# A change to a kernel

A Trainium2 kernel in raw Bass. Each change is traced through the code before it is run; then its result is given, and at the end why.

## The inputs

From the reference program:

~~~python
D_MODEL = 1024
BATCH = 1
SEQ = 256
DEPTH = 1
N_HEADS_ATTN = 8
HEAD_DIM = 64
D_ATTN = N_HEADS_ATTN * HEAD_DIM
Q_BLOCK = 128
D_SSM = D_MODEL // 2
SSM_GROUP = 16
N_SSM_GROUPS = D_SSM // SSM_GROUP
SSM_STATE = 64
DT_MIN = 1e-3
DT_MAX = 1e-1
N_EXPERT_GROUPS = 4
EXPERTS_PER_GROUP = 8
N_EXPERTS = N_EXPERT_GROUPS * EXPERTS_PER_GROUP
TOP_K = 2
D_EXPERT = D_MODEL // 4
D_IN_PROJ = 3 * D_ATTN + N_HEADS_ATTN + D_SSM + 2 * D_MODEL
EPS = 1e-6
NEG_INF = -1e30
DEPTH_2 = 2
N_MIXERS = 2
MEM_LEN = 256
MEM_HEADS = 4
MEM_WIDTH = MEM_HEADS * HEAD_DIM
MIX_WIDTH = D_MODEL - MEM_WIDTH
CONV_WIDTH = 31
MOBA_HEADS = MIX_WIDTH // HEAD_DIM
MOBA_BLOCK = 256
MOBA_TOPK = 3
Q_CHUNK = 64
N_GROUPS = 4
EXPERT_TOPK = 2
D_EXPERT_2 = 512
LN_EPS = 1e-5
DEEPNORM_ALPHA = (2 * DEPTH_2) ** 0.25
DEEPNORM_BETA = (8 * DEPTH_2) ** -0.25
N_CONV_LAYERS = (DEPTH_2 + 1) // 2
N_MOBA_LAYERS = DEPTH_2 // 2
_drawn_inputs = setup_inputs
def setup_inputs(seed=0):
    out = dict(first_inputs(seed))
    for name, value in second_inputs(seed + 1).items():
        if name != "x":
            out[name + "_2"] = value
    return out
def setup_inputs(seed=0):
    import zlib
    import numpy as np
    out = dict(_drawn_inputs(seed))
    spreads = {}
    factors = {'norm_mix_g': 3.116,
     'q_norm_g': 8.0,
     'k_norm_g': 5.363,
     'ssm_A_re': 64.0,
     'ssm_B_re': 3.074,
     'ssm_C_re': 2.871,
     'b_router_group': 12.714,
     'b_router_expert': 14.719,
     'conv_dw_b_2': 5.36,
     'conv_ln_g_2': 74.06,
     'conv_ln_b_2': 71.112,
     'b_rg_2': 7.703,
     'b_re_2': 21.683,
     'norm_ffn_g': 3.304}
    for name, (base, spread) in spreads.items():
        noise = np.random.default_rng([zlib.crc32(name.encode()), seed]).standard_normal(out[name].shape)
        drawn = base * np.exp(spread * noise) if base else spread * noise
        out[name] = __import__('jax').numpy.asarray(drawn.astype(out[name].dtype))
    for name, factor in factors.items():
        out[name] = (out[name] * factor).astype(out[name].dtype)
    return out
~~~

## The kernel

This version passes the check below. Parts that the changes do not touch are left out, as marked.

~~~python
from contextlib import ExitStack
import numpy as np
import concourse.bass as bass
from concourse import mybir
ALU = mybir.AluOpType
ACT = mybir.ActivationFunctionType
AX = mybir.AxisListType
F32 = mybir.dt.float32
I32 = mybir.dt.int32
P = 128
D = 1024
KD = D // P
T = 256
TH = T // P
HD = 64
NE, NG, EPG = 32, 4, 8
# ... lines 17 to 24 left out
NIDS = T + CAPS["e2"]
BLOCK = 32
NJ = 16
NQ = 4
HALF_T = 128
LEVELS = 7
SIGMOID_AT = 4
POOL_LEVELS = 4
KEYS_AT, VALUES_AT = 2, 3
TAPS = 31
# ... lines 35 to 41 stand in the diff
SLOT = 4096
NSLOT = 6
NBUF = 4
NBUF1 = 2
# ... lines 46 to 51 left out
VEC = {}
_n = 0
for _name, _w in (("mix_g", KD), ("qg", 1), ("kg", 1), ("a_re", NJ), ("a_im", NJ), ("log_dt", NJ),
                  ("d_skip", NQ), ("dw_b", MT), ("ln_g", MT), ("ln_b", MT), ("dw_w", MT * TAPS),
# ... lines 56 to 69 left out
def _build(ctx, nc, ins, out):
    def sb(name, shape, dt=F32):
        return ctx.enter_context(nc.sbuf_tensor(name, shape, dt))
    sems = {}
    def flag(name):
        if name not in sems:
            sems[name] = ctx.enter_context(nc.semaphore(name))
        return sems[name]
    space = sb("space", [P, NSLOT * SLOT + 15360])
# ... lines 79 to 81 left out
    x_sb = sb("x_sb", [P, TH, D])
    xT = sb("xT", [P, KD, T])
# ... lines 84 to 87 left out
    ones_row = sb("ones", [P, 2 * P])
    ones = ones_row[:, 0:P]
    before = sb("before", [P, P])
# ... lines 91 to 93 left out
    vec = sb("vec", [P, NVEC])
# ... lines 95 to 101 left out
    small = sb("small", [P, 256])
# ... lines 103 to 107 left out
    def at(off, *dims):
        n = int(np.prod(dims))
        a = arena[:, off:off + n]
        if len(dims) == 1:
            return a
        names = "abcd"[:len(dims)]
        return a.rearrange(f"p ({' '.join(names)}) -> p {' '.join(names)}",
                           **{c: d for c, d in zip(names[:-1], dims[:-1])})
    V = lambda name: vec[:, VEC[name][0]:VEC[name][1]]
    gates = at(0, 16, T)
    h_tok = at(0, TH, D)
# ... lines 119 to 121 left out
    mixedT = at(4096, KD, T)
# ... lines 123 to 128 left out
    yg = at(13312, NQ, T)
    ya = at(14336, 4, T)
    powers = ring[:, 3, :].rearrange("p (c j t) -> p c j t", c=2, j=NJ)
    b_rows = ring[:, 4, 0:1024].rearrange("p (c q s) -> p c q s", c=2, q=NQ)
# ... lines 133 to 152 stand in the diff
    qT3m = at(6144, 2, T)
    xh = at(0, TH, D)
    S = at(2048, 2, TH, P)
    S_half = at(12544, 256).bitcast(mybir.dt.bfloat16).rearrange("p (a h c) -> p a h c", a=2, h=TH)
    hi_mid = xT[:, :, :].rearrange("p k t -> p (k t)").bitcast(mybir.dt.bfloat16).rearrange("p (n h d) -> p n h d", n=2, h=TH)
# ... lines 158 to 161 left out
    xg = at(3328, 2, KD, P)
    sg = at(5376, 512)
    hT = at(5888, 4, P)
    og = at(6400, D)
# ... lines 166 to 208 left out
    rest = (og, tiles["e2"][3][:, 1, :, :].rearrange("p k c -> p (k c)"))
# ... lines 210 to 223 left out
    psum = ctx.enter_context(nc.psum_tensor("psum", [P, 8, 512], F32))
    bank_full = [flag(f"bank_full{b}") for b in range(8)]
    bank_free = [flag(f"bank_free{b}") for b in range(8)]
    plan, uses = {}, [0] * 8
    def use(name, bank):
        plan[name] = (bank, uses[bank])
        uses[bank] += 1
    turn = [0]
    def use2(*name):
        use(name, turn[0] % 2)
        turn[0] += 1
# ... lines 235 to 252 left out
        for th in range(TH):
            use2(w, th)
    use2("f")
    for th in range(TH):
        use2("v", th)
    for w in ("qT", "kT"):
        for th in range(TH):
# ... lines 260 to 271 left out
    for n in range(4):
        use2("res1", n)
    before_rank = {}
    def plan_moe(name):
        for n in range(4):
            use((name + "xT", n), (4, 5, 2, 3)[n] if name == "e3" else 2 + n)
        use((name + "logits",), 6)
        use((name + "count",), 6)
        before_rank[name] = uses[7]
        use((name + "rank",), 7)
    plan_moe("e1")
    before_moe = {"e1": list(uses)}
    use(("memk",), 5)
    use(("memv",), 6)
# ... lines 286 to 297 stand in the diff
    before_moe["e2"] = list(uses)
    plan_turn("x3T", 4)
    use2("qm3")
    for th in range(TH):
        use2("mv1", th)
    for n in range(3):
        use2("mq", n)
    plan_attention("at3m", 4)
    for n in range(3):
        use2("mk", n)
    for th in range(TH):
        use2("mv0", th)
    plan_attention("at3", 12)
    for n in range(4):
        use(("res3", n), (0, 1, 2, 3)[n])
    plan_moe("e3")
    before_moe["e3"] = list(uses)
    def open_bank(pe, *name):
        b, m = plan[name]
        if m:
            pe.wait_ge(bank_free[b], m)
        return b
    def close_bank(ins, *name):
        ins.then_inc(bank_full[plan[name][0]], 1)
    def full(eng, *name):
        b, m = plan[name]
        eng.wait_ge(bank_full[b], m + 1)
        return psum[:, b, :]
    def read_out(ins, *name):
        ins.then_inc(bank_free[plan[name][0]], 1)
    def evacuated(eng, *name):
        b, m = plan[name]
        eng.wait_ge(bank_free[b], m + 1)
# ... lines 331 to 345 left out
    for part, (names, width) in enumerate(zip(STREAM, (3, NSLOT, NSLOT))):
# ... lines 347 to 363 left out
    def load_chunk(sp, c):
        s, _, prior = where[c]
# ... lines 366 to 372 left out
    def chunk(pe, c, inner):
        s, before_, _ = where[c]
        pe.wait_ge(loaded[2 * s], 16 * (before_ + 1))
        return ring[:, s, :].rearrange("p (k n) -> p k n", n=inner)
# ... lines 377 to 390 left out
        return [e + n for n in ("_sel", "_gd", "_d21", "_split") + (() if e == "e1" else ("_rest0", "_rest1", "_parts")) + ("_items",) + (("_tap_col",) if e == "e1" else ())]
    def normed(ln, e):
        return [ln + "_var0", e + "_tok0", ln + "_var1", e + "_tok1a", e + "_tok"]
# ... lines 394 to 400 stand in the diff
        + [f"conv_gate{n}" for n in range(MT)] + ["conv_std", "ln21_std0", "ln21_std1", "e2_ge", "e2_p2", "e2_hi", "gain_T", "e2_mid0", "e2_mid1", "ln22_std0", "x3_0", "ln22_std1", "x3_1",
                                                  "ln31_std0", "ln31_std1", "e3_ge", "e3_p2", "e3_hi", "e3_mid0", "e3_mid1", "ln32_std0", "ln32_std1"],
        "pool": ["ident", "c_zeros", "masks", "alpha_id", "no_sum", "powers_low", "tap_id", "tap_w", "spans"]}
# ... lines 404 to 409 left out
    def after(eng, who, name):
        eng.wait_ge(finished[who], milestones[who].index(name) + 1)
# ... lines 412 to 431 left out
    def _(sp):
        for th in range(TH):
            sp.dma_start(x_sb[:, th, :], ins["x"][th * P:(th + 1) * P, :]).then_inc(flag(f"x_loaded{th}"), 16)
# ... lines 435 to 438 left out
        for jj in range(4):
            r = slice(32 * jj, 32 * jj + 32)
            for c_ in range(2):
                own = ins["b_blk"][c_].rearrange("p (q j) s -> p q j s", q=NQ)[r, :, jj, :]
                sp.dma_start(b_rows[r, c_, :, :], own).then_inc(flag("b_loaded"), 16)
# ... lines 444 to 519 left out
        for th, name in enumerate(("x_final0", "x_final")):
            after(sp, "vec", name)
            sp.dma_start(out[th * P:(th + 1) * P, :], x_sb[:, th, :]).then_inc(flag("stored"), 16)
        sp.wait_ge(flag("stored"), 32)
    @block.gpsimd
    def _(po):
        made = flag("pool_made")
        n = [0]
        def step(ins_):
            n[0] += 1
            ins_.then_inc(made, 1)
            po.wait_ge(made, n[0])
        step(po.memset(ident[:, :], 0.0))
        step(po.affine_select(out=ident[:, :], in_=ident[:, :], compare_op=ALU.not_equal, fill=1.0, base=0,
                              pattern=[[-1, P]], channel_multiplier=1))
# ... lines 535 to 549 left out
        step(po.affine_select(out=before[:, :], in_=before[:, :], compare_op=ALU.is_gt, fill=0.0, base=0,
                              pattern=[[1, P]], channel_multiplier=-1))
        step(po.iota(col_id[:, :], pattern=[[1, NIDS]], base=0, channel_multiplier=0,
                     allow_small_or_imprecise_dtypes=True))
        for c0, first, width in ((0, 2 * BLOCK, BLOCK), (BLOCK, 3 * BLOCK, BLOCK), (2 * BLOCK, 0, 2 * BLOCK)):
# ... lines 555 to 570 left out
        for k in range(POOL_LEVELS):
# ... lines 572 to 579 left out
            step(po.tensor_tensor(pw[:, 0, :, Lk:2 * Lk], t1, t2, ALU.subtract))
# ... lines 581 to 584 left out
        step(po.memset(tap_id[:, :], 0.0))
        for g in range(STACK):
            step(po.affine_select(out=tap_id[:, :], in_=tap_id[:, :], compare_op=ALU.not_equal, fill=1.0, base=-g * BLOCK,
                                  pattern=[[-1, BLOCK]], channel_multiplier=1))
# ... lines 589 to 604 stand in the diff
        mm = pe.matmul
        for name in per_step:
            pe.sem_inc(flag("moe_" + name), SEED)
        for s in used:
            pe.sem_inc(s, SEED)
        for e in ("e1", "e2", "e3"):
            pe.sem_inc(flag(e + "_ovf_pe"), OVF_PE)
        def turn_to_T(name, src, ready=None, which=range(4)):
            for n in which:
# ... lines 614 to 616 left out
                if name in ("x2T", "x3T"):
                    after(pe, ("vec", "act")[kk], f"{name[0:2]}_{th}")
# ... lines 619 to 625 left out
        def to_T(w, cols, name, rhs, K=KD):
            b = open_bank(pe, *name)
            for n, c in enumerate(cols):
                for k in range(K):
                    last = mm(psum[:, b, n * T:(n + 1) * T], w[:, k, c * P:(c + 1) * P], rhs[:, k, :],
                              start=(k == 0), stop=(k == K - 1))
            close_bank(last, *name)
        def to_tok(w, c0, c1, name, th, lhs, k0=0, K=KD, start=True, stop=True, close=True):
            b = open_bank(pe, *name) if start else plan[name][0]
            for k in range(K):
                last = mm(psum[:, b, 0:c1 - c0], lhs[:, k0 + k, th * P:(th + 1) * P], w[:, k, c0:c1],
                          start=(start and k == 0), stop=(stop and k == K - 1))
# ... lines 638 to 644 stand in the diff
                if n < heads:
                    p, th, W = attention_unit(n, causal)
                    banks = [open_bank(pe, name, "score", n, j) for j in range(2)]
                    for j, b in enumerate(banks):
                        r = slice(j * HD, (j + 1) * HD)
                        last = mm(psum[:, b, 0:W], qT[r, p, th * P:(th + 1) * P], kT(p)[r, 0:W], start=True, stop=not forget)
                        if not forget:
                            close_bank(last, name, "score", n, j)
                    if forget:
                        for j, b in enumerate(banks):
# ... lines 655 to 661 stand in the diff
                    p, th, W = attention_unit(m, causal)
                    evacuated(pe, name, "pt", m)
                    b = open_bank(pe, name, "pv", p) if th == 0 else plan[(name, "pv", p)][0]
                    for s in range(W // P):
                        for j in range(2):
                            last = mm(psum[j * HD:(j + 1) * HD, b, th * P:(th + 1) * P], v(s, 2 * p + j),
                                      PT_buf[:, m % 2, j, s * P:(s + 1) * P], start=(s == 0), stop=(s == W // P - 1))
                    if th:
                        close_bank(last, name, "pv", p)
                m = n - LAG
                if 0 <= m < heads:
                    p, th, W = attention_unit(m, causal)
                    b = open_bank(pe, name, "pt", m)
                    attn_wait(pe, name, "probs", m + 1)
                    for j in range(2):
                        for s in range(W // P):
                            last = pe.transpose(psum[:, b, j * T + s * P:j * T + (s + 1) * P],
                                                P_buf[:, buf(m) + j, s * P:(s + 1) * P], ident[:, :])
                    close_bank(last, name, "pt", m)
            for _ in between:
                pass
        def to_T_steps(w, cols, name, rhs, K=KD, at_once=1):
            b = open_bank(pe, *name)
            for n, c in enumerate(cols):
                for k in range(K):
                    last = mm(psum[:, b, n * T:(n + 1) * T], w[:, k, c * P:(c + 1) * P], rhs[:, k, :],
                              start=(k == 0), stop=(k == K - 1))
                    if (n, k) == (len(cols) - 1, K - 1):
                        close_bank(last, *name)
                    if k % at_once == at_once - 1:
                        yield
        def first_tokens(e, tok):
            turn_to_T(e + "xT", tok, (e + "_tok0", None), range(2))
        def residual(name, chunks, lhs, e, tok):
            w = [chunk(pe, c, D) for c in chunks]
            for n in range(4):
                th, hf = n // 2, n % 2
# ... lines 699 to 713 left out
        def moe(e, tok):
# ... lines 715 to 758 left out
            def gather_parts(par, half):
# ... lines 760 to 762 left out
                for k in range(4):
                    cols = slice((4 * half + k) * P, (4 * half + k + 1) * P)
# ... lines 765 to 769 left out
            if e == "e2":
                pe.wait_ge(flag("gain_rows"), 16)
                pe.transpose(psum[:, 5, 0:2 * KD], gain_rows[:, :], ident[0:2 * KD, 0:2 * KD]).then_inc(flag("gain_turned"), 1)
# ... lines 773 to 944 left out
        for th in range(TH):
# ... lines 946 to 1000 left out
        last = mm(psum[0:8, b, 0:T], brow[0:1, 0:8], ones_row[0:1, :], start=False, stop=True)
# ... lines 1002 to 1016 left out
        for th in range(TH):
# ... lines 1018 to 1047 left out
        attention("at1", 8, qT1, lambda p: kT1[:, p, :], lambda s, h: v_tok[:, s, h * HD:(h + 1) * HD], True, True,
                  between=glu_and_ssm())
        for p in range(4):
            evacuated(pe, "at1", "pv", p)
        w = chunk(pe, "pa", D)
        for n in range(4):
            to_T(w, (2 * n, 2 * n + 1), ("pa", n), ya, K=4)
        residual("res1", ("wo0", "wo1"), mixedT, "e1", xh)
        moe("e1", xh)
        turn_to_T("x2T", x_sb)
        wait_T("x2T")
        w = chunk(pe, "c3", 512)
# ... lines 1060 to 1115 stand in the diff
        w = chunk(pe, "m4", 512)
        to_T(w, (2, 3), ("qm3",), xT)
        for th in range(TH):
            to_tok(w, 0, 256, ("mv1", th), th, xT)
        w = chunk(pe, "m0", 512)
        to_T(w, (0, 1), ("mq", 0), xT)
        evacuated(pe, "qm3")
        def more_projections():
            yield from to_T_steps(chunk(pe, "m0", 512), (2, 3), ("mq", 1), xT)
            yield from to_T_steps(chunk(pe, "m1", 512), (0, 1), ("mq", 2), xT)
        attention("at3m", 4, qT3m, lambda p: mem_k[:, p, :], lambda s, h: mem_v[:, s, h * HD:(h + 1) * HD], False,
                  between=more_projections())
        w = chunk(pe, "m1", 512)
        to_T(w, (2, 3), ("mk", 0), xT)
# ... lines 1130 to 1133 left out
        for th in range(TH):
# ... lines 1135 to 1138 left out
        for th in range(TH):
# ... lines 1140 to 1142 left out
        def project_out(n, k, started):
            th, hf = n // 2, n % 2
# ... lines 1145 to 1165 left out
        attention("at3", 12, qT3, lambda p: kT3[:, p, :], lambda s, h: v3[:, s, h * HD:(h + 1) * HD], True,
                  between=first_outputs())
# ... lines 1168 to 1174 left out
    def _(ac):
        act = ac.activation
        chain = flag("act_chain")
        n_chain = [0]
        def step(ins_):
            n_chain[0] += 1
            ins_.then_inc(chain, 1)
            ac.wait_ge(chain, n_chain[0])
        def copy_out(name, dst, src):
            read_out(act(dst, src, ACT.Copy), *name)
        def attention(name, heads, out_T, hooks={}):
            causal = name in ("at1", "at3")
            nbuf, buf = buffers(name)
            LAG = nbuf // 2
            for n in range(heads + LAG + 1):
                if n in hooks:
                    hooks[n]()
                if n < heads:
                    p, th, W = attention_unit(n, causal)
                    attn_wait(ac, name, "logits", n + 1)
                    for j in range(2):
                        k = buf(n) + j
                        act(P_buf[:, k, 0:W], P_buf[:, k, 0:W], ACT.Exp, bias=nmax[:, k:k + 1],
                            accum_out=psums[:, k:k + 1]).then_inc(flag("attn_exp"), 1)
                m = n - LAG
                if 0 <= m < heads:
                    p, th, W = attention_unit(m, causal)
                    src = full(ac, name, "pt", m).rearrange("p (j t) -> p j t", j=2)
                    copy_out((name, "pt", m), PT_buf[:, m % 2, :, 0:W], src[:, :, 0:W])
                m = n - LAG - 1
                if m >= 0 and m % 2:
                    src = full(ac, name, "pv", m // 2)
                    copy_out((name, "pv", m // 2), out_T[:, m // 2, :], src[:, 0:T])
        def moe(e):
# ... lines 1209 to 1212 left out
            def gathered(par):
                act(xg[:, par, 0:4, :], psum[:, 4, :].rearrange("p (k c) -> p k c", k=4), ACT.Copy).then_inc(flag("moe_xgA"), 1)
# ... lines 1215 to 1242 left out
            def step_(u, i):
# ... lines 1244 to 1247 left out
                act(sg[:, 0:FW], psum[:, 5, 0:FW], ACT.Silu).then_inc(flag("moe_silu"), 1)
# ... lines 1249 to 1251 left out
                act(hT[:, 0:F, :], psum[:, 5, 0:FW].rearrange("p (f c) -> p f c", f=F), ACT.Copy).then_inc(flag("moe_hT"), 1)
                moe_wait(ac, e, "down", c(1))
                act(og[:, 0:512], psum[:, 4, :], ACT.Copy).then_inc(flag("moe_outA"), 1)
# ... lines 1255 to 1266 left out
            with ac.If(n > 0):
                with ac.Fori(0, n) as k_:
                    ac.wait_ge(flag(e + "_ovf_pe"), k_ * OVF_PE + (OVF_PE + 2))
                    act(sg[:, 0:FW], psum[:, 5, 0:FW], ACT.Silu).then_inc(flag(e + "_ovf_silu"), 1)
        after(ac, "pool", "ident")
        step(act(table_junk, ident[:, 0:1], ACT.Sqrt))
        for th in range(TH):
# ... lines 1274 to 1279 left out
        def take_T(name, which=(1, 3)):
# ... lines 1281 to 1305 left out
        step(act(f_e, f_abs, ACT.Exp, scale=-1.0))
        step(act(f_l, f_e, ACT.Ln, bias=1.0))
        finish(ac, "act", "f_ln")
        for th in range(TH):
            src = full(ac, "v", th)
            copy_out(("v", th), v_tok[:, th, :], src)
        for th in range(TH):
# ... lines 1313 to 1315 left out
        for th in range(TH):
# ... lines 1317 to 1319 left out
        src = full(ac, "F")
# ... lines 1321 to 1336 left out
        for th in range(TH):
# ... lines 1338 to 1343 left out
            step(act(rms_r[:, th:th + 1], rms_r[:, th:th + 1], ACT.Sqrt, scale=1.0 / D))
# ... lines 1345 to 1350 left out
        after(ac, "vec", "e1_sum")
        for th in range(TH):
            if th:
                after(ac, "vec", "e1_sum1")
            step(act(x_sb[:, th, 512:D], psum[:, 2 * th + 1, :], ACT.Copy))
            finish(ac, "act", f"x2_{th}")
# ... lines 1357 to 1393 stand in the diff
                step(act(ln_r[:, th:th + 1], ln_r[:, th:th + 1], ACT.Sqrt))
                finish(ac, "act", name + f"_std{th}")
                if e:
                    take_T(e + "xT", (2 * th + 1,))
                if name == "ln22":
                    after(ac, "vec", f"ln22_off{th}")
                    step(act(x_sb[:, th, 512:D], psum[:, 2 * th + 1, :], ACT.Identity, bias=ln_off[:, th:th + 1], scale=ln_r[:, th:th + 1]))
                    finish(ac, "act", f"x3_{th}")
        layer_norm("ln21", "e2")
        after(ac, "vec", "e2_tok")
        load_rows(3)
        moe("e2")
        layer_norm("ln22")
        for n in (1, 3):
            src = full(ac, "x3T", n).rearrange("p (k t) -> p k t", k=4)
            for k in range(4):
                last = act(xT[:, 4 + k, (n // 2) * P:(n // 2 + 1) * P], src[:, k, :], ACT.Identity,
                           bias=gain_T[:, 1, 4 + k:5 + k], scale=gain_T[:, 0, 4 + k:5 + k])
            read_out(last, "x3T", n)
        for th in range(TH):
# ... lines 1414 to 1419 left out
        for th in range(TH):
# ... lines 1421 to 1430 left out
    def _(ve):
        chain = flag("vec_chain")
        n_chain = [0]
        tt, ts, stt = ve.tensor_tensor, ve.tensor_scalar, ve.scalar_tensor_tensor
        def step(ins_):
            n_chain[0] += 1
            ins_.then_inc(chain, 1)
            ve.wait_ge(chain, n_chain[0])
        def counted(ins_):
            n_chain[0] += 1
            ins_.then_inc(chain, 1)
            return n_chain[0]
        def tell(name):
            finish(ve, "vec", name)
# ... lines 1445 to 1448 left out
        def rows_over(a, n):
            return a.unsqueeze(1).broadcast_to([P, n, a.shape[1]])
        def take_T(name, scale=None, which=range(4)):
# ... lines 1452 to 1461 left out
        def attention(name, heads, op, scalar, causal, hooks={}):
            nbuf, buf = buffers(name)
            for n in range(heads + 1):
                if n in hooks:
                    hooks[n]()
                if n < heads:
                    p, th, W = attention_unit(n, causal)
                    for j in range(2):
                        full(ve, name, "score", n, j)
                    b, k = plan[(name, "score", n, 0)][0], buf(n)
                    if n >= nbuf:
                        full(ve, name, "pt", n - nbuf)
                    dst, src = P_buf[:, k:k + 2, 0:W], psum[:, b:b + 2, 0:W]
                    if name == "at1":
                        for j in range(2):
                            read_out(stt(out=dst[:, j, :], in0=src[:, j, :], scalar=scalar(2 * p + j, th), in1=mask[:, th, 0:W],
                                         op0=op, op1=ALU.add), name, "score", n, j)
                    else:
                        if causal:
                            ins_ = stt(out=dst, in0=src, scalar=scalar(2 * p, th), in1=rows_over(mask[:, th, 0:W], 2), op0=op, op1=ALU.add)
                        else:
                            ins_ = ts(dst, src, scalar(2 * p, th), None, op)
                        read_out(ins_, name, "score", n, 0)
                        evacuated(ve, name, "score", n, 0)
                        ve.sem_inc(bank_free[b + 1], 1)
                m = n - 1
                if m >= 0:
                    attn_wait(ve, name, "exp", m + 1)
                    km = buf(m)
                    inverted = counted(ve.reciprocal(precip[:, km:km + 2], psums[:, km:km + 2]))
                if n < heads:
                    for j in range(2):
                        evacuated(ve, name, "score", n, j)
                    ve.tensor_reduce(nmax[:, k:k + 2], dst, AX.X, ALU.max, negate=True).then_inc(flag("attn_logits"), 1)
                if m >= 0:
                    Wm = attention_unit(m, causal)[2]
                    ve.wait_ge(chain, inverted)
                    for j in range(2):
                        ts(P_buf[:, km + j, 0:Wm], P_buf[:, km + j, 0:Wm], precip[:, km + j:km + j + 1], None, ALU.mult).then_inc(flag("attn_probs"), 1)
        def stats(n, src=None):
            th, hf = n // 2, n % 2
            step(ve.bn_stats(bn6[:, th, hf, :], x_sb[:, th, hf * 512:(hf + 1) * 512] if src is None else src))
        def add_half(name, n, alpha):
            th, hf = n // 2, n % 2
# ... lines 1506 to 1577 left out
        def split_pairs():
# ... lines 1579 to 1585 left out
            ve.wait_ge(chain, n)
            step(ve.tensor_copy(split[:, 0, :], r_choice))
        def moe(e):
# ... lines 1589 to 1631 left out
            own = rank[:, :, 0:NE]
# ... lines 1633 to 1721 left out
            step(ts(first_slot, first_slot, r_caps[:, 0:1], -float(T), ALU.add, ALU.add))
            step(tt(there, r_pos[:, NE - 1:NE].broadcast_to([P, I]), col_id[:, 0:I], ALU.is_gt))
            step(tt(first_slot, first_slot, there, ALU.mult))
            step(ts(first_slot, first_slot, float(T), None, ALU.add))
# ... lines 1726 to 1731 left out
            step(ve.tensor_copy(ovf[:, 0:2 * NOVF + 1], r_list[:, 0:2 * NOVF + 1]))
            tell(e + "_items")
            if e == "e1":
                taps = V("dw_w").rearrange("p (n k) -> p n k", n=MT)
# ... lines 1736 to 1742 stand in the diff
                for n in range(1, STEPS[e]):
                    if n == VALUES_AT:
                        src = full(ve, "memv")
                        read_out(ve.tensor_copy(mem_v[:, :, :], src.rearrange("p (a t) -> p a t", a=2)), "memv")
# ... lines 1747 to 1754 left out
            with ve.If(n > 0):
                moe_wait(ve, e, "scattered", STEPS[e])
                with ve.Fori(0, n) as k_:
                    ve.wait_ge(ovp, k_ * OVF_PE + OVF_PE)
                    for x in range(X):
# ... lines 1760 to 1763 left out
                        tt(s3, rows_over(col_id[:, bass.ds(item, CAP)], TH), rank_x, ALU.is_equal).then_inc(ovv, 1)
# ... lines 1765 to 1778 left out
        for th in range(TH):
# ... lines 1780 to 1797 left out
        step(stt(out=sc(7), in0=sc(6), scalar=-TWO_PI_HI, in1=s_th, op0=ALU.mult, op1=ALU.add))
        step(stt(out=sc(7), in0=sc(6), scalar=-TWO_PI_LO, in1=sc(7), op0=ALU.mult, op1=ALU.add))
        step(ts(sc(5), sc(7), SIN_MAX, -SIN_MAX, ALU.min, ALU.max))
        step(stt(out=sc(6), in0=sc(5), scalar=-1.0, in1=sc(5), op0=ALU.mult, op1=ALU.min))
# ... lines 1802 to 1804 left out
        for k in range(LEVELS):
# ... lines 1806 to 1808 left out
            ve.wait_ge(chain, n)
# ... lines 1810 to 1831 left out
        for c_ in range(2):
# ... lines 1833 to 1840 left out
            ve.wait_ge(chain, n)
        after(ve, "pool", "powers_low")
        for k in range(POOL_LEVELS, LEVELS):
# ... lines 1844 to 1852 left out
            ve.wait_ge(chain, n0)
            counted(tt(powers[:, 0, :, Lk:2 * Lk], p1, p2, ALU.subtract))
            ve.wait_ge(chain, n1)
            step(tt(powers[:, 1, :, Lk:2 * Lk], p3, p4, ALU.add))
        carry = ssm_s[:, 12:16, 0:4]
        def ssm_states(q):
# ... lines 1859 to 1864 left out
            for half in range(2):
# ... lines 1866 to 1872 left out
                ve.wait_ge(chain, n0)
                counted(tt(w_[:, 0, :, :], tmp[:, 0, :, :], zs[:, 0, :, :], ALU.add))
                ve.wait_ge(chain, n1)
# ... lines 1876 to 1884 left out
                ve.wait_ge(chain, n)
# ... lines 1886 to 1888 left out
                ve.wait_ge(chain, n0)
                counted(tt(w_[:, 0, :, :], tmp[:, 0, :, :], w_[:, 0, :, :], ALU.subtract))
                ve.wait_ge(chain, n1)
# ... lines 1892 to 1910 left out
        for th in range(TH):
# ... lines 1912 to 1914 left out
        src = full(ve, "f")
        read_out(ve.tensor_copy(f_raw, src[0:8, 0:T]), "f")
        evacuated(ve, "f")
        step(stt(out=f_abs, in0=f_raw, scalar=-1.0, in1=f_raw, op0=ALU.mult, op1=ALU.max))
# ... lines 1919 to 1921 left out
        for th in range(TH):
# ... lines 1923 to 1926 left out
        step(stt(out=f_log, in0=f_raw, scalar=0.0, in1=f_l, op0=ALU.min, op1=ALU.subtract))
# ... lines 1928 to 1956 left out
        for n in range(4):
            src = full(ve, "pa", n).rearrange("p (a t) -> p a t", a=2)
            read_out(tt(mix_tmp, src, gates[:, 2 * n:2 * n + 2, :], ALU.mult), "pa", n)
# ... lines 1960 to 1967 left out
        for th in range(TH):
            if th:
                rest_ready("e1")
# ... lines 1971 to 2024 stand in the diff
        sum_stats("ln22", 0, 1)
        rest_ready("e2")
        sum_stats("ln22", 2)
        for th in range(TH):
# ... lines 2029 to 2031 left out
            step(ts(ln_off[:, th:th + 1], bn2[:, th, 0:1], ln_r[:, th:th + 1], -1.0, ALU.mult, ALU.mult))
            tell(f"ln22_off{th}")
            step(ts(x_sb[:, th, 0:512], psum[:, 2 * th, :], ln_r[:, th:th + 1], ln_off[:, th:th + 1], ALU.mult, ALU.add))
            tell(f"x3_{th}")
# ... lines 2036 to 2041 left out
        src = full(ve, "qm3").rearrange("p (a t) -> p a t", a=2)
# ... lines 2043 to 2049 left out
        for r, op in enumerate((ALU.mult, ALU.add)):
            for th in range(TH):
                last = counted(tt(x_sb[:, th, :], x_sb[:, th, :], rows[:, r, :], op))
            ve.wait_ge(chain, last)
# ... lines 2054 to 2062 left out
        for th in range(TH):
# ... lines 2064 to 2087 left out
def _layout(a):
# ... lines 2089 to 2099 left out
    for n in range(3):
        cols = [cw[:, c + P * (2 * n + m):c + P * (2 * n + m + 1)] for m in range(2) for c in (0, MIX)]
# ... lines 2102 to 2153 left out
~~~

## The check

Each version is built for the chip and then run in the instruction-level simulator with its race detector on. The run must end, and the outputs must be finite and agree with the reference within bounds. A version can fail by a data race, a semaphore race, a deadlock, NaN or inf, wrong values, a read of memory that it has not written, or a refusal by the build. The simulator fills memory that was never written with NaN and refuses most reads of bytes that still belong to an earlier tile.

## Change 1, to the kernel above

~~~diff
--- before.py
+++ after.py
@@ -35,7 +35,7 @@
 MIX = 768
 MT = MIX // P
 PAD = TAPS - 1
-VEC_TILES = 2
+HEAD_TILES = 4
 STACK = 4
 WINDOWS = (TAPS + STACK) // STACK
 SPAN = T + STACK * (WINDOWS - 1)
@@ -133,20 +133,24 @@
     c_cols = ring[:, 4, 1024:2048].rearrange("p (c j n) -> p c j n", c=2, j=NJ)
     PT_buf = sb("PT_buf", [P, 2, 2, T])
     P_buf = rows[:, :, :].rearrange("p a (b t) -> p (a b) t", b=4)
-    gatez = at(0, MT, T)
-    hpad = at(2048, MT, PAD + T)
-    conv = at(3840, MT, T)
-    sq = at(5376, MT, T)
-    stat = at(6912, 4, T)
-    qT2 = at(8192, 2, T)
+    conv = at(0, MT, T)
+    qT2 = at(1536, 2, T)
+    memT2 = at(2048, 2, T)
+    gatez = at(2560, 2, T)
+    stat = at(2560, 4, T)
+    hpad = at(3584, 3, T)
+    spans = at(4608, 4 * STACK, SPAN)
+    sq = at(4608, MT, T)
+    convT2 = at(6144, MT, T)
     yT = at(9216, KD, T)
-    tap_w = at(11264, MT - VEC_TILES, STACK, WINDOWS, BLOCK)
+    tap_w = at(9216, MT, STACK, WINDOWS, BLOCK)
     tap_id = sb("tap_id", [P, BLOCK])
-    tap_col = sb("tap_col", [P, MT - VEC_TILES, STACK, WINDOWS])
-    spans = [at(5376, 9, SPAN), at(9216, 5, SPAN), at(1536, 1, SPAN), at(8704, 1, SPAN)]
-    span_at = [a[:, n, :] for a in spans for n in range(a.shape[1])]
+    tap_col = sb("tap_col", [P, MT, STACK, WINDOWS])
+    eps = small[:, 14:15]
     def stacked(n, m):
-        return span_at[(n - VEC_TILES) * STACK + m]
+        return spans[:, n % 4 * STACK + m, :]
+    def mixed2(k):
+        return convT2[:, k, :] if k < MT else memT2[:, k - MT, :]
     qT3 = at(0, MT, T)
     kT3 = at(3072, MT, T)
     v3 = at(4608, TH, MIX)
@@ -286,12 +290,13 @@
     plan_turn("x2T", 4)
     use(("qm2",), 4)
     for n in range(MT):
-        use(("conv", n), (0, 1, 2, 3, 6, 7)[n])
+        use(("conv", n), n % 2)
     plan_attention("at2", 4)
-    for n in range(VEC_TILES, MT, 2):
-        use2("depthwise", n)
-    use2("mean")
-    use2("var")
+    for n, bank in ((0, 6), (2, 7), (4, 6), (5, 7)):
+        use(("depthwise", n), bank)
+    use(("head_mean",), 0)
+    use(("mean",), 1)
+    use(("var",), 0)
     for n in range(4):
         use(("res2", n), 2 + n)
     plan_moe("e2")
@@ -394,7 +399,7 @@
     milestones = {
         "vec": ["x_ms0", "h_tok0", "x_ms1", "h_tok1", "ssm_adt", "ssm_angle", "ssm_powers2", "ssm_state0",
                 "ssm_state1", "qk_ms", "f_abs", "qk_tok", "logf"] + [f"ssm_state{n}" for n in range(2, 2 * NQ)] + ["y_ssm", "x1_0", "x1_1", "x1_ms0", "e1_tok0", "x1_2", "x1_3", "x1_ms1", "e1_tok1a", "e1_tok"] + moe_steps("e1")
-        + ["e1_sum", "x2_0", "e1_sum1", "x2_1"] + [f"glu_in{n}" for n in range(MT)] + ["conv_done", "conv_off0", "conv_off2", "conv_off4", "conv_var"]
+        + ["e1_sum", "x2_0", "e1_sum1", "x2_1"] + [f"glu_in{n}" for n in range(MT)] + ["conv_off0", "conv_off2", "conv_off4", "conv_off5", "conv_var"]
         + normed("ln21", "e2") + moe_steps("e2") + ["e2_sum", "ln22_var0", "ln22_off0", "x3_0", "ln22_var1", "ln22_off1", "x3_1"] + normed("ln31", "e3") + moe_steps("e3")
         + ["e3_sum", "ln32_var0", "x_final0", "ln32_var1", "x_final"],
         "act": ["x_sq0", "x_rms0", "x_sq1", "x_rms1", "ssm_dt", "ssm_mag", "ssm_sin", "qk_rms", "f_ln", "x1_sq0", "x1_rms0", "x1_sq1", "x1_rms1", "e1_ge", "e1_p2", "x2_0", "x2_1"]
@@ -589,16 +594,15 @@
         finish(po, "pool", "tap_id")
         after(po, "vec", "e1_tap_col")
         full(po, "memv")
-        for tile in range(MT - VEC_TILES):
+        for tile in range(MT):
             step(po.tensor_tensor(tap_w[:, tile, :, :, :].rearrange("p m k c -> p (m k) c"),
                                   tap_id[:, :].unsqueeze(1).broadcast_to([P, STACK * WINDOWS, BLOCK]),
                                   tap_col[:, tile, :, :].rearrange("p m k -> p (m k)").unsqueeze(2).broadcast_to([P, STACK * WINDOWS, BLOCK]),
                                   ALU.mult))
         finish(po, "pool", "tap_w")
         po.wait_ge(flag("moe_sum_ready"), 1)
-        for a in spans:
-            for cols in (slice(0, PAD), slice(SPAN - STACK, SPAN)):
-                step(po.memset(a[:, :, cols], 0.0))
+        for cols in (slice(0, PAD), slice(SPAN - STACK, SPAN)):
+            step(po.memset(spans[:, :, cols], 0.0))
         finish(po, "pool", "spans")
     @block.tensor
     def _(pe):
@@ -638,7 +642,7 @@
             if close:
                 close_bank(last, *name)
             return last
-        def attention(name, heads, qT, kT, v, causal, forget=False, between=iter(())):
+        def attention(name, heads, qT, kT, v, causal, forget=False, between=iter(()), fill=lambda n: 4):
             nbuf, buf = buffers(name)
             LAG = nbuf // 2
             for n in range(heads + LAG + 1):
@@ -655,7 +659,7 @@
                             r = slice(j * HD, (j + 1) * HD)
                             last = mm(psum[:, b, 0:W], head_sel[r, 2 * p + j, :], nF[r, 0:W], start=False, stop=True)
                             close_bank(last, name, "score", n, j)
-                for _ in range(4):
+                for _ in range(fill(n)):
                     next(between, None)
                 m = n - LAG - 1
                 if m >= 0:
@@ -1060,56 +1064,78 @@
         to_T(w, (0, 1), ("qm2",), xT)
         def conv_in(n):
             w = chunk(pe, f"c{n // 2}", 512)
-            to_T(w, (2 * (n % 2), 2 * (n % 2) + 1), ("conv", n), xT)
-        for n in range(MT):
-            conv_in(n)
+            yield from to_T_steps(w, (2 * (n % 2), 2 * (n % 2) + 1), ("conv", n), xT, KD, 2)
+        def depthwise(n):
+            pe.wait_ge(flag("stacked"), (n + 1) * STACK * STACK // 2)
+            pe.wait_ge(flag("stacked_too"), (n + 1) * STACK * STACK // 2)
+            b = plan[("depthwise", n - 1)][0] if n in (1, 3) else open_bank(pe, "depthwise", n)
+            half = n % 2 if n < HEAD_TILES else 0
+            for k in range(WINDOWS):
+                for m in range(STACK):
+                    last = mm(psum[m * BLOCK:(m + 1) * BLOCK, b, half * T:(half + 1) * T], tap_w[:, n, m, k, :],
+                              stacked(n, m)[:, k * STACK:k * STACK + T], start=(k == 0), stop=(k == WINDOWS - 1))
+            if n not in (0, 2):
+                close_bank(last, "depthwise", n if n >= HEAD_TILES else n - 1)
+        def convolution():
+            for n in range(MT):
+                yield from conv_in(n)
+                if n == 2:
+                    after(pe, "pool", "tap_w")
+                if n >= 2:
+                    depthwise(n - 2)
+                    yield
         evacuated(pe, "qm2")
         evacuated(pe, "memk")
         evacuated(pe, "memv")
-        def depthwise():
-            after(pe, "pool", "tap_w")
-            for n in range(VEC_TILES, MT):
-                for name in ("stacked", "stacked_too"):
-                    pe.wait_ge(flag(name), (n - VEC_TILES + 1) * STACK * STACK // 2)
-                b = plan[("depthwise", n - 1)][0] if n % 2 else open_bank(pe, "depthwise", n)
-                for k in range(WINDOWS):
-                    for m in range(STACK):
-                        last = mm(psum[m * BLOCK:(m + 1) * BLOCK, b, n % 2 * T:(n % 2 + 1) * T], tap_w[:, n - VEC_TILES, m, k, :],
-                                  stacked(n, m)[:, k * STACK:k * STACK + T], start=(k == 0), stop=(k == WINDOWS - 1))
-                    if n % 2 and k == WINDOWS - 1:
-                        close_bank(last, "depthwise", n - 1)
-                    yield
         attention("at2", 4, qT2, lambda p: mem_k[:, p, :], lambda s, h: mem_v[:, s, h * HD:(h + 1) * HD], False,
-                  between=depthwise())
-        for n in range(VEC_TILES, MT, 2):
-            evacuated(pe, "depthwise", n)
-        after(pe, "vec", "conv_done")
+                  between=convolution(), fill=lambda n: 2 if n < 4 else 4)
+        for p in range(2):
+            evacuated(pe, "at2", "pv", p)
+        w2o = [chunk(pe, c, D) for c in ("w2o0", "w2o1")]
+        def project_mem(n):
+            th, hf = n // 2, n % 2
+            b = open_bank(pe, "res2", n)
+            for k in (6, 7):
+                mm(psum[:, b, :], mixed2(k)[:, th * P:(th + 1) * P], w2o[1][:, k % 4, hf * 512:(hf + 1) * 512],
+                   start=(k == MT), stop=False)
+        def sums(name, src, ks):
+            b = plan[name][0]
+            for k in ks:
+                last = mm(psum[:, b, 0:T], ones[:, :], src[:, k, :], start=(k == 0), stop=(k in (HEAD_TILES - 1, MT - 1)))
+            return last
+        evacuated(pe, "depthwise", 0)
+        evacuated(pe, "depthwise", 2)
+        open_bank(pe, "head_mean")
+        close_bank(sums(("head_mean",), conv, range(HEAD_TILES)), "head_mean")
+        depthwise(4)
+        project_mem(0)
+        depthwise(5)
+        project_mem(1)
+        project_mem(2)
+        after(pe, "vec", "conv_off0")
+        after(pe, "vec", "conv_off2")
         b = open_bank(pe, "mean")
         for k in range(MT):
+            if k >= HEAD_TILES:
+                after(pe, "vec", f"conv_off{k}")
             last = mm(psum[:, b, 0:T], ones[:, :], conv[:, k, :], start=(k == 0), stop=(k == MT - 1))
         close_bank(last, "mean")
+        project_mem(3)
         b = open_bank(pe, "var")
         for k in range(MT):
-            if k % 2 == 0:
-                pe.wait_ge(flag("conv_sq"), k // 2 + 1)
+            pe.wait_ge(flag("conv_sq"), (1, 1, 2, 2, 3, 4)[k])
             last = mm(psum[:, b, 0:T], ones[:, :], sq[:, k, :], start=(k == 0), stop=(k == MT - 1))
         close_bank(last, "var")
-        for p in range(2):
-            evacuated(pe, "at2", "pv", p)
-        w = [chunk(pe, c, D) for c in ("w2o0", "w2o1")]
-        for ks in (range(MT, KD), range(MT)):
-            for n in range(4):
-                th, hf = n // 2, n % 2
-                if ks[0] == 0 and n == 3:
-                    first_tokens("e2", x_sb)
-                b = open_bank(pe, "res2", n) if ks[0] else plan[("res2", n)][0]
-                for k in ks:
-                    if ks[0] == 0 and n == 0:
-                        pe.wait_ge(flag("conv_out"), k + 1)
-                    last = mm(psum[:, b, :], yT[:, k, th * P:(th + 1) * P], w[k // 4][:, k % 4, hf * 512:(hf + 1) * 512],
-                              start=(k == MT), stop=(k == MT - 1))
-                if ks[0] == 0:
-                    close_bank(last, "res2", n)
+        for n in range(4):
+            th, hf = n // 2, n % 2
+            if n == 3:
+                first_tokens("e2", x_sb)
+            for k in range(MT):
+                if n == 0:
+                    pe.wait_ge(flag("conv_out"), k + 1)
+                last = mm(psum[:, plan[("res2", n)][0], :], mixed2(k)[:, th * P:(th + 1) * P],
+                          w2o[k // 4][:, k % 4, hf * 512:(hf + 1) * 512], start=False, stop=(k == MT - 1))
+            close_bank(last, "res2", n)
         moe("e2", x_sb)
         turn_to_T("x3T", x_sb)
         wait_T("x3T")
@@ -1357,37 +1383,46 @@
         take_T("x2T")
         def stack_taps(n):
             after(ac, "vec", f"glu_in{n}")
+            if n >= 4:
+                full(ac, "depthwise", 0)
             for m in (0, 1):
                 for g in range(STACK):
                     width = min(T, SPAN - PAD + g)
                     act(stacked(n, m)[g * BLOCK:(g + 1) * BLOCK, PAD - g:PAD - g + width],
-                        hpad[m * BLOCK:(m + 1) * BLOCK, n, PAD:PAD + width], ACT.Copy).then_inc(flag("stacked"), 1)
+                        hpad[m * BLOCK:(m + 1) * BLOCK, n % 3, 0:width], ACT.Copy).then_inc(flag("stacked"), 1)
         def conv_gate(n):
             full(ac, "conv", n)
-            step(act(gatez[:, n, :], psum[:, plan[("conv", n)][0], T:2 * T], ACT.Sigmoid))
+            if n >= 2:
+                after(ac, "vec", f"glu_in{n - 2}")
+            step(act(gatez[:, n % 2, :], psum[:, plan[("conv", n)][0], T:2 * T], ACT.Sigmoid))
             finish(ac, "act", f"conv_gate{n}")
-        for n in range(MT):
-            conv_gate(n)
-            if n == VEC_TILES:
-                after(ac, "pool", "spans")
-            if n >= VEC_TILES:
-                stack_taps(n)
-        attention("at2", 4, yT[:, MT:KD, :])
-        for n in range(VEC_TILES, MT, 2):
+        def take_depthwise(n):
             src = full(ac, "depthwise", n)
-            for x in range(2):
+            for x in range(2 if n < HEAD_TILES else 1):
                 last = act(conv[:, n + x, :], src[:, x * T:(x + 1) * T], ACT.Identity, bias=V("dw_b")[:, n + x:n + x + 1])
             read_out(last, "depthwise", n)
+        def first_taps():
+            after(ac, "pool", "spans")
+            stack_taps(0)
+        attention("at2", 4, memT2, {4: lambda: conv_gate(0), 5: first_taps, 6: lambda: conv_gate(1)})
+        stack_taps(1)
+        for n in range(2, MT):
+            conv_gate(n)
+            stack_taps(n)
+            if n == 4:
+                take_depthwise(0)
+        take_depthwise(2)
         load_rows(1)
-        for n in range(0, MT, 2):
+        for n in (0, 2, 4, 5):
             after(ac, "vec", f"conv_off{n}")
-            act(sq[:, n:n + 2, :], conv[:, n:n + 2, :], ACT.Square).then_inc(flag("conv_sq"), 1)
+            cols = slice(n, n + 2 if n < HEAD_TILES else n + 1)
+            act(sq[:, cols, :], conv[:, cols, :], ACT.Square).then_inc(flag("conv_sq"), 1)
         after(ac, "vec", "conv_var")
-        step(act(stat[:, 1, :], stat[:, 1, :], ACT.Sqrt))
+        step(act(stat[:, 1, :], stat[:, 1, :], ACT.Sqrt, bias=eps))
         finish(ac, "act", "conv_std")
         for n in range(MT):
             ac.wait_ge(flag("conv_norm"), n + 1)
-            act(yT[:, n, :], conv[:, n, :], ACT.Silu, bias=V("ln_b")[:, n:n + 1], scale=V("ln_g")[:, n:n + 1]).then_inc(flag("conv_out"), 1)
+            act(convT2[:, n, :], conv[:, n, :], ACT.Silu, bias=V("ln_b")[:, n:n + 1], scale=V("ln_g")[:, n:n + 1]).then_inc(flag("conv_out"), 1)
         def layer_norm(name, e=None):
             for th in range(TH):
                 after(ac, "vec", name + f"_var{th}")
@@ -1736,7 +1771,7 @@
                 step(ve.memset(tap_col[:, :, :, :], 0.0))
                 for g in range(STACK):
                     for m in range(STACK):
-                        own = taps[m * BLOCK:(m + 1) * BLOCK, VEC_TILES:MT, g:TAPS:STACK]
+                        own = taps[m * BLOCK:(m + 1) * BLOCK, :, g:TAPS:STACK]
                         last_ = counted(ve.tensor_copy(tap_col[g * BLOCK:(g + 1) * BLOCK, :, m, 0:own.shape[2]], own))
                 ve.wait_ge(chain, last_)
                 tell("e1_tap_col")
@@ -1971,54 +2006,59 @@
             step(ve.tensor_copy(x_sb[:, th, 0:512], psum[:, 2 * th, :]))
             tell(f"x2_{th}")
         take_T("x2T")
-        ve.memset(hpad[:, :, 0:PAD], 0.0)
+        step(ve.memset(eps, 1e-5))
         src = full(ve, "qm2").rearrange("p (a t) -> p a t", a=2)
         read_out(ve.tensor_copy(qT2, src), "qm2")
-        tap = flag("conv_tap")
-        dw = V("dw_w")
         def glu_in(n):
             after(ve, "act", f"conv_gate{n}")
             src = full(ve, "conv", n)
-            read_out(tt(hpad[:, n, PAD:PAD + T], src[:, 0:T], gatez[:, n, :], ALU.mult), "conv", n)
+            if n >= 3:
+                ve.wait_ge(flag("stacked"), (n - 2) * STACK * STACK // 2)
+            read_out(tt(hpad[:, n % 3, :], src[:, 0:T], gatez[:, n % 2, :], ALU.mult), "conv", n)
             evacuated(ve, "conv", n)
             tell(f"glu_in{n}")
         def stack_taps(n):
+            if n >= 4:
+                full(ve, "depthwise", 0)
             for m in (2, 3):
                 for g in range(STACK):
                     width = min(T, SPAN - PAD + g)
                     ve.tensor_copy(stacked(n, m)[g * BLOCK:(g + 1) * BLOCK, PAD - g:PAD - g + width],
-                                   hpad[m * BLOCK:(m + 1) * BLOCK, n, PAD:PAD + width]).then_inc(flag("stacked_too"), 1)
-        for n in range(VEC_TILES):
+                                   hpad[m * BLOCK:(m + 1) * BLOCK, n % 3, 0:width]).then_inc(flag("stacked_too"), 1)
+        attention("at2", 4, ALU.mult, lambda h, th: HD ** -0.5, False)
+        after(ve, "pool", "spans")
+        for n in range(MT):
             glu_in(n)
-        after(ve, "pool", "spans")
-        for k in range(TAPS):
-            if k % 7 == 0 and k:
-                glu_in(VEC_TILES + k // 7 - 1)
-                stack_taps(VEC_TILES + k // 7 - 1)
-            for n in range(VEC_TILES):
-                w = dw[:, n * TAPS + k:n * TAPS + k + 1]
-                if k:
-                    ve.wait_ge(tap, VEC_TILES * (k - 1) + n + 1)
-                    stt(out=conv[:, n, :], in0=hpad[:, n, k:k + T], scalar=w, in1=conv[:, n, :], op0=ALU.mult, op1=ALU.add).then_inc(tap, 1)
-                else:
-                    ts(conv[:, n, :], hpad[:, n, 0:T], w, V("dw_b")[:, n:n + 1], ALU.mult, ALU.add).then_inc(tap, 1)
-        attention("at2", 4, ALU.mult, lambda h, th: HD ** -0.5, False)
-        ve.wait_ge(tap, VEC_TILES * TAPS)
-        tell("conv_done")
+            stack_taps(n)
+        m_head, m_rest, rstd, m_sq = (stat[:, n, :] for n in (0, 2, 1, 3))
+        src = full(ve, "head_mean")
+        read_out(ts(m_head, src[:, 0:T], 1.0 / (HEAD_TILES * P), None, ALU.mult), "head_mean")
+        evacuated(ve, "head_mean")
+        for n in range(0, HEAD_TILES, 2):
+            step(tt(conv[:, n:n + 2, :], conv[:, n:n + 2, :], rows_over(m_head, 2), ALU.subtract))
+            tell(f"conv_off{n}")
+        for n in range(HEAD_TILES, MT):
+            src = full(ve, "depthwise", n)
+            read_out(stt(out=conv[:, n, :], in0=src[:, 0:T], scalar=V("dw_b")[:, n:n + 1], in1=m_head, op0=ALU.add, op1=ALU.subtract),
+                     "depthwise", n)
+            evacuated(ve, "depthwise", n)
+            tell(f"conv_off{n}")
         src = full(ve, "mean")
-        read_out(ts(stat[:, 0, :], src[:, 0:T], 1.0 / MIX, None, ALU.mult), "mean")
+        read_out(ts(m_rest, src[:, 0:T], 1.0 / MIX, None, ALU.mult), "mean")
         evacuated(ve, "mean")
-        for n in range(0, MT, 2):
-            step(tt(conv[:, n:n + 2, :], conv[:, n:n + 2, :], rows_over(stat[:, 0, :], 2), ALU.subtract))
-            tell(f"conv_off{n}")
+        step(tt(m_sq, m_rest, m_rest, ALU.mult))
         src = full(ve, "var")
-        read_out(ts(stat[:, 1, :], src[:, 0:T], 1.0 / MIX, 1e-5, ALU.mult, ALU.add), "var")
+        read_out(stt(out=rstd, in0=src[:, 0:T], scalar=1.0 / MIX, in1=m_sq, op0=ALU.mult, op1=ALU.subtract), "var")
         evacuated(ve, "var")
         tell("conv_var")
+        ve.wait_ge(flag("conv_sq"), 4)
+        for n in range(0, MT, 2):
+            last = counted(tt(conv[:, n:n + 2, :], conv[:, n:n + 2, :], rows_over(m_rest, 2), ALU.subtract))
         after(ve, "act", "conv_std")
-        step(ve.reciprocal(stat[:, 1, :], stat[:, 1, :]))
+        step(ve.reciprocal(rstd, rstd))
+        ve.wait_ge(chain, last)
         for n in range(MT):
-            tt(conv[:, n, :], conv[:, n, :], stat[:, 1, :], ALU.mult).then_inc(flag("conv_norm"), 1)
+            tt(conv[:, n, :], conv[:, n, :], rstd, ALU.mult).then_inc(flag("conv_norm"), 1)
         residual_norm("res2", "ln21", 1, "e2")
         moe("e2")
         sum_ready("e2")
~~~

### Trace

1. The diff, hunk by hunk.
 - Constants: `VEC_TILES` goes, `HEAD_TILES = 4` comes. All six conv tiles now run on the tensor engine.
 - Arena map: `conv`, `qT2`, `memT2`, `gatez`, `stat`, `hpad` (3 tiles, no pad), `spans` (one block of 16), `sq`, `convT2` and `tap_w` (6 tiles) move. `eps`, `stacked` and `mixed2` are new or rewritten.
 - Banks: `conv` on n % 2, `depthwise` 0, 2, 4, 5 on 6, 7, 6, 7, `head_mean` 0, `mean` 1, `var` 0.
 - Milestones: `conv_done` goes, `conv_off5` comes.
 - Pool: six `tap_w` tiles, one `spans` memset loop.
 - PE: `fill`, `convolution()`, `depthwise`, `project_mem`, `sums`, new order for mean, var and res2.
 - ACT: hooks in `at2`, `take_depthwise`, four squares, `Sqrt` with `bias=eps`, `convT2`.
 - DVE: tap columns for all tiles, attention before the GLU, the shift by the head mean, variance as E[x²] − m².

2. Arena ranges in floats. `WINDOWS` = 35 // 4 = 8 and `SPAN` = 256 + 28 = 284. `conv` 0–1536, `qT2` 1536–2048, `memT2` 2048–2560, `gatez` 2560–3072, `stat` 2560–3584, `hpad` 3584–4352, `spans` 4608 + 16·284 = 9152, `sq` 4608–6144, `convT2` 6144–7680, `tap_w` 9216 + 6·4·8·32 = 15360. The last ends exactly at the 15360 floats that `space` has beyond the ring. Overlaps to test: `gatez`/`stat`, `sq`/`spans`, `convT2`/`spans`. Whether an e1 buffer lives in 9216–11264 while Pool writes `tap_w` depends on lines left out.

3. PE issue inside `at2`. Does a conv step stall the attention? `act` hooks reach 6, so the loop is meant to run n = 0..6 (LAG 2; `buffers` is left out). Fills: 2·4 + 4·3 = 20. With `at_once` 2 each `conv_in` has 8 yields: conv 0 closes at fill 8 (n = 3), conv 1 at fill 16 (n = 5), conv 2 opens bank 0 at fill 17 (n = 6). That open waits for `glu_in(0)`, which needs `conv_gate0`, issued by ACT at its n = 4 after a bank closed at PE n = 3. DVE's attention ends after `probs` of unit 3, with no need of pv 3. ACT at n = 5 waits for `glu_in0`, which DVE reaches by then. No cycle.

4. Banks 6 and 7. Could `depthwise(0)` open before attention has opened its own uses there? It follows the eighth yield of `conv_in(2)`, beyond the 20 fills, so it is issued from `for _ in between: pass`. Plan order and issue order agree. Bank 0 goes conv 0, 2, 4, head_mean, var; bank 1 goes conv 1, 3, 5, mean. Closed.

5. Tap flow. Each tile adds 8 to `stacked` (m 0, 1 by four g) and 8 to `stacked_too`. `depthwise(0)` waits for 8 and 8, `depthwise(3)` for 32, `depthwise(5)` for 48: equal to the totals. `hpad` slot 0 is rewritten by `glu_in(3)` after `stacked` ≥ 8. Tile 4 rewrites `spans` 0–3 after `full(…, "depthwise", 0)`, which is closed by tile 1's last matmul; tile 5's rewrite of 4–7 is covered by the same close. Window 7 reads columns 28..284. The g = 0 row writes 30..284 and g = 3 writes 27..283, with column 283 memset. Fully written.

6. `depthwise` closes. n = 0, 2 do not close; n = 1, 3 close names 0, 2; n = 4, 5 close themselves, with `half` 0. Tile 1's start on the same bank clears only bits and leaves tile 0's finished data, as the Trainium skill states for PSUM. Closed.

7. Milestones on DVE: glu_in0..5, conv_off0, 2, 4, 5, conv_var, in listed order. `Sqrt` takes `bias=eps`, a [P, 1] operand set by `step(ve.memset(eps, 1e-5))`. Whether another name shares column 14 of `small` is in omitted lines.

8. `stat` over `gatez`: `m_head` is written at 2560 by DVE after `full(ve, "head_mean")`. The last `gatez` read is DVE's own `glu_in(5)`, followed by `evacuated`. Closed.

9. `sq` over `spans`. Does anything hold the first square until tiles 4 and 5 have been convolved? PE issues:
 `close_bank(sums(("head_mean",), conv, range(HEAD_TILES)), "head_mean")`, then `depthwise(4)`, `project_mem(0)`, `depthwise(5)`.
 `depthwise(4)` reads `stacked(4, m)` = `spans[:, 0..3, :]`, that is 4608–5744. DVE waits only for `full(ve, "head_mean")`, shifts `conv[0:2]` and does `tell("conv_off0")`. ACT, having finished `take_depthwise(2)`, does `after(ac, "vec", "conv_off0")` and then `act(sq[:, cols, :], conv[:, cols, :], ACT.Square)` with cols 0:2, writing 4608–5120. The head_mean close stands before `depthwise(4)` in PE's stream, so it says nothing about those reads. ACT's last wait on a depthwise bank is for name 2, tiles 2 and 3.

10. Is there another edge? `load_rows(1)` sits between; its body is omitted, but it names the `rows` load and none of the printed waits there concerns tiles 4 or 5. DVE's `full(ve, "depthwise", 4)` comes after both `conv_off0` and `conv_off2`, so neither of the first two squares inherits it. The second square (5120–5632) meets tile 4's slots 1 to 3 in the same way. The third waits for `conv_off4`, hence tile 4 but not tile 5; it writes 5632–5888 while `depthwise(5)` reads 5744–6880. Only the fourth is safe. The Trainium skill's architecture overview says that engines run in parallel and order only through semaphores, so the write and the reads are unordered.

11. Remaining places. `convT2` is written after `conv_norm`, downstream of `mean`, which needs `conv_off5` and so tile 5's matmuls. `project_mem` reads `memT2` after both pv evacuations, and its start=(k == 6) opens four separate banks that are continued with start False. `var` waits for conv_sq 1, 1, 2, 2, 3, 4. The second subtraction waits for `conv_sq` 4 and `full` of `mean`. These close.

12. Weighing. Semaphore counts and queues run to the end, with no cycle in the printed lines. The fault met first is ACT's square over span slots that PE's late depthwise matmuls still read. The missing order exists on every schedule, and the timing is tight too: two short DVE ops against 32 matmuls of tile 4. A race detector would report it before any value comparison. The forecast is a data race on `sq`/`spans` at arena 4608.

Verdict before the run: it fails with a data race (chance of passing: 7 in 100).

### Result

The version failed with a data race.

~~~text
RaceCondition: Single-core race (core 0)
WRITE(space) without proper synchronization with prior op READ(space) which is PE instruction #1801, but this WRITE is only synchronized with PE instructions through #1800.
Prior Instruction I-3814 :  PE Matmult wait:S[bank_free6]>=19 out=[dt.float32@psum_set+3072:[[4096, 32], [1, 256]]] in=[dt.float32@space_set+29184:[[39936, 128], [1, 256]], dt.float32@space_set+37888:[[39936, 128], [1, 32]]] start_tensor_calc=True stop_tensor_calc=False tile_size=(128, 32) tile_position=(0, 0) 
Current Instruction I-6817 : ACT Activation wait:S[vec_finished]>=46 out=[dt.float32@space_set+29184:[[39936, 128], [1, 512]]] in=[dt.float32@space_set+24576:[[39936, 128], [1, 512]], 0, 1, 0] func=ActivationFunctionType.Square  update:S[conv_sq]++1
~~~

## Trying a fix

Step 9 found it: ACT I-6817 writes `space` 24576 + 4608, the first `sq` pair, which PE #1801, tile 4's first matmul into bank 6, still reads. #1800 ends head_mean. Step 10's later squares need the same cure: one ACT wait for tile 5's close.

~~~diff
--- before.py
+++ after.py
@@ -1414,4 +1414,5 @@
         take_depthwise(2)
         load_rows(1)
+        full(ac, "depthwise", 5)
         for n in (0, 2, 4, 5):
             after(ac, "vec", f"conv_off{n}")
~~~

Tile 5's close follows every matmul that reads `spans`, so one wait orders all four squares. PE reaches it without needing a square: bank 7 is freed by `take_depthwise(2)`, which ACT issues earlier, and `conv_sq` is awaited only at `var`. No map or count changes. What remains is a fault hidden behind this one, such as column 14 of `small` or an early load over moved buffers, in lines left out. Chance of passing: 85 in 100.

The patched version passed the check.

The run confirms the order that the added wait supplies; the patched version was not run on a chip. It cures the fault but adds more order than needed: the first two squares meet only tile 4, yet now also wait for tile 5, giving up that overlap. Two claims are too wide: the fourth square was already safe, and "`conv_sq` is awaited only at `var`" overlooks DVE's `ve.wait_ge(flag("conv_sq"), 4)`. The forecast's hidden-fault remark guessed at left-out lines.

## Why change 1 failed

Two engines that share bytes are ordered only by a wait that covers the last access; the Trainium skill's architecture overview says that engines synchronize only through semaphores. Before the change `sq` also lay over `spans`, but PE issued `mean` after every depthwise matmul, and DVE told `conv_off0` only after `mean`. The new `head_mean` closes before tiles 4 and 5.

A chip would be exposed too: the overview calls unsynchronized concurrent access to the same memory a real hazard, and squares could replace tap inputs still being read (not run).

The trace in hindsight. The forecast was right. Step 9 decided it, with the exact pair, and step 10 adds the second and third squares, which the run stopped before showing. The message bears out step 10's reading of `load_rows(1)`: it supplied no order after #1800. Steps 2 (e1 buffers), 3 (`buffers`) and 7 (column 14 of `small`) rested on left-out lines; the patched version's passing run raised no fault there.

To carry over. When one buffer lies over another, and a change moves either of them or the signal that the writer waits for, check that the writer's wait covers the last read of the shared bytes and not just a close issued before it.
